# A change to a kernel

A Trainium2 kernel in raw Bass. Each change is traced through the code before it is run; then its result is given, and at the end why.

## The inputs

From the reference program:

~~~python
D_MODEL = 1024
BATCH = 1
SEQ = 256
DEPTH = 1
PLE_DIM = 256
HEAD_DIM = 64
D_MIX = D_MODEL
SB_HEADS = D_MIX // 2 // HEAD_DIM
RET_HEADS = D_MIX // 2 // HEAD_DIM
SB_WIDTH = SB_HEADS * HEAD_DIM
RET_WIDTH = RET_HEADS * HEAD_DIM
D_IN = 3 * SB_WIDTH + 4 * RET_WIDTH
Q_BLOCK = 128
RET_CHUNK = 128
ROPE_BASE = 10000.0
N_EXPERTS = 32
TOP_K = 4
D_EXPERT = D_MODEL
SWIGLU_LIMIT = 7.0
SWIGLU_ALPHA = 1.702
MOE_BLOCK = 128
EPS = 1e-6
DEPTH_2 = 2
CHUNK = 64
N_MIXERS = 2
N_LAYERS_A = (DEPTH_2 + 1) // 2
N_LAYERS_B = DEPTH_2 // 2
SGU_BLOCK = 128
SGU_WIDTH = 2 * D_MODEL
SGU_GROUPS = 16
SGU_GROUP_DIM = SGU_WIDTH // SGU_GROUPS
RWKV_HEAD_DIM = 64
RWKV_HEADS = D_MODEL // RWKV_HEAD_DIM
DECAY_LORA = 64
AAA_LORA = 64
MV_LORA = 32
GATE_LORA = 128
FFN_HIDDEN = 4 * D_MODEL
RMS_EPS = 1e-6
LN_EPS = 1e-5
GN_EPS = 64e-5
_drawn_inputs = setup_inputs
def setup_inputs(seed=0):
    out = dict(first_inputs(seed))
    for name, value in second_inputs(seed + 1).items():
        if name != "x":
            out[name + "_2"] = value
    return out
def setup_inputs(seed=0):
    import zlib
    import numpy as np
    out = dict(_drawn_inputs(seed))
    spreads = {}
    factors = {'sb_q_gain': 3.634,
     'sb_k_gain': 2.885,
     'b_up_gate': 5.627,
     'b_down': 6.476,
     'g_ple_norm': 8.0,
     'sgu_b_in_2': 6.988,
     'sgu_ln_g_2': 5.258,
     'sgu_ln_b_2': 8.0,
     'rwkv_w_lora_a_2': 8.0,
     'rwkv_w_lora_b_2': 8.0,
     'rwkv_a0_2': 7.311,
     'rwkv_k_k_2': 29.043,
     'rwkv_k_a_2': 5.419,
     'rwkv_ln_g_2': 6.317,
     'rwkv_ln_b_2': 28.106}
    for name, (base, spread) in spreads.items():
        noise = np.random.default_rng([zlib.crc32(name.encode()), seed]).standard_normal(out[name].shape)
        drawn = base * np.exp(spread * noise) if base else spread * noise
        out[name] = __import__('jax').numpy.asarray(drawn.astype(out[name].dtype))
    for name, factor in factors.items():
        out[name] = (out[name] * factor).astype(out[name].dtype)
    return out
~~~

## The kernel

This version passes the check below. Parts that the changes do not touch are left out, as marked.

~~~python
from contextlib import ExitStack
import numpy as np
import concourse.bass as bass
from concourse import mybir
F32 = mybir.dt.float32
F32R = mybir.dt.float32r
BF16 = mybir.dt.bfloat16
I32 = mybir.dt.int32
U32 = mybir.dt.uint32
ALU = mybir.AluOpType
ACT = mybir.ActivationFunctionType
AX = mybir.AxisListType
P = 128
T = 256
TC = T // P
D = 1024
KC = D // P
BANK = 512
HD = 64
HEADS = 8
PAIRS = HEADS // 2
# ... lines 22 to 26 left out
MAX_EXTRA = T * TOPK // (CAP + 1) + 1
# ... lines 28 to 35 stand in the diff
EPS = 1e-6
# ... lines 37 to 39 left out
RH = 16
# ... lines 41 to 59 left out
        self.sem, self.n = sem, 0
# ... lines 61 to 64 left out
class Core:
    def __init__(self, nc, dram, out, ctx):
# ... lines 67 to 75 left out
        self.xT = ctx.enter_context(nc.sbuf_tensor("xT", [P, KC, T], F32))
        self.ident = ctx.enter_context(nc.sbuf_tensor("ident", [P, P], F32))
        self.cols = ctx.enter_context(nc.sbuf_tensor("cols", [P, NCOLS], F32))
        self.diag = ctx.enter_context(nc.sbuf_tensor("diag", [P, TC, P], F32))
        self.stat = ctx.enter_context(nc.sbuf_tensor("stat", [P, 8], F32))
        self.banks = ctx.enter_context(nc.psum_tensor("banks", [P, 8, BANK], F32))
# ... lines 82 to 84 left out
    def dve_rstd(self, dve, ins, var, work=None):
# ... lines 86 to 94 left out
    def open_experts(self):
        self.experts = es = ExitStack()
        def sb(name, shape, dt=F32):
            return es.enter_context(self.nc.sbuf_tensor(name, shape, dt))
        def sem(name):
            self.expert_semaphores.append(self.nc.alloc_semaphore(name))
            return self.expert_semaphores[-1]
        self.expert_semaphores = []
        self.front = sb("front", [P, FRONT * SLOT])
        self.w_router = sb("w_router_sb", [P, KC, EXPERTS])
        self.b_router = sb("b_router_sb", [P, EXPERTS])
        self.upto = sb("upto", [P, P])
# ... lines 107 to 111 left out
        self.router_in, self.r_const_in, self.list_in, self.b_down_in = (sem(n) for n in (
            "router_in", "r_const_in", "list_in", "b_down_in"))
        self.up_in = [sem(f"up_in{q}") for q in range(UPS)]
        self.down_in = [sem(f"down_in{h}") for h in range(DOWNS)]
    def slot(self, i):
        return self.front[:, i * SLOT:(i + 1) * SLOT]
    def load_up(self, sp, e, q, slot=None, landed=None):
        sp.dma_start(slot or self.slot(UP_SLOT[q]), self.dram["w_up"][bass.ds(e * P, P), q * SLOT:(q + 1) * SLOT]).then_inc(
            landed or self.up_in[q], 16)
    def load_down(self, sp, e, h, slot=None, landed=None):
        sp.dma_start(slot or self.slot(DOWN_SLOT[h]), self.dram["w_down"][bass.ds(e * (2 * P) + h * P, P), :]).then_inc(
            landed or self.down_in[h], 16)
# ... lines 124 to 128 left out
        for tile, name in ((self.upto, "upto"), (self.number, "number"), (self.expert_no, "expert_no"),
                           (self.extra_col, "extra_col")):
# ... lines 131 to 148 left out
        at = COLS[name][0] + c
        return self.cols[:, at:at + n]
    def row(self, name):
        at, n = ROWS[name]
# ... lines 153 to 156 left out
    def __init__(self, core, es, tag, gain, xn, first_bank=0):
        self.core, self.gain, self.xn, self.b0 = core, gain, xn, first_bank
# ... lines 159 to 218 left out
        self.core, self.gain, self.b0 = core, gain, first_bank
# ... lines 220 to 251 left out
def keep_busy(c, bank, n):
    for i in range(n):
        c.nc.tensor.matmul(c.banks[:, bank, 0:P], c.ident[:, :], c.ident[:, :], start=True, stop=True)
def matmuls(nc, out, lhs, rhs, start=True, stop=True):
    n = len(lhs)
    for i in range(n):
        ins = nc.tensor.matmul(out, lhs[i], rhs[i], start=start and i == 0, stop=stop and i == n - 1)
    return ins
def mixer_stage(c):
# ... lines 261 to 269 left out
        x_part = [under.enter_context(nc.sbuf_tensor(f"m_x_{n}", [P, KC, T], F32R)) for n in ("hi", "lo")]
# ... lines 271 to 273 left out
    with ExitStack() as es:
        def sb(name, shape, dt=F32):
            return es.enter_context(nc.sbuf_tensor(f"m_{name}", shape, dt))
        def sem(name):
            return c.semaphore(f"m_{name}")
# ... lines 279 to 299 left out
        warm = sb("warm", [P, 1])
# ... lines 301 to 311 left out
        rstd, eps_sq = c.stat[:, 0:TC], c.stat[:, TC:2 * TC]
# ... lines 313 to 324 left out
        squared, squares_read, scaled, roped = (sem(n) for n in ("squared", "squares_read", "scaled", "roped"))
# ... lines 326 to 332 left out
        s_done, s_decayed, r_done = sem("s_done"), sem("s_decayed"), sem("r_done")
# ... lines 334 to 342 stand in the diff
            return slice(HD * (h % 2), HD * (h % 2) + HD)
        with nc.Block() as block:
            @block.sync
            def _(sp):
                sp.dma_start(c.ident[:, :], d["ident"]).then_inc(ident_in, 16)
# ... lines 348 to 352 left out
                def load(at):
                    s = ORDER[at]
                    sp.dma_start(raw[:, at % 2, :, :], w_in[:, :, s * HW:(s + 1) * HW]).then_inc(w_seg[at], 16)
# ... lines 356 to 375 left out
                sp.wait_ge(soft_done, PAIRS)
                sp.wait_ge(roped, 2)
                c.load_up(sp, 0, 0)
                sp.wait_ge(arg_done, PAIRS)
                c.load_up(sp, 0, 1)
# ... lines 381 to 389 stand in the diff
                def step(at, k):
# ... lines 391 to 432 left out
                def values(p):
# ... lines 434 to 444 left out
                    for h in heads:
                        ins = nc.tensor.matmul(out[h][:, 0:T], v[h][:, 0, :], w[h][:, 0:T], start=False, stop=True,
                                               skip_group_check=True)
                    ins.then_inc(y_done, 1)
                def retention_scores(p):
                    if p:
                        pe.wait_ge(s_decayed, p)
                    scores(Z_B, rkT, rqT, p, True).then_inc(s_done, 1)
                def retention_values(p):
                    pe.wait_ge(s_decayed, p + 1)
                    pe.wait_ge(v_centred, 1)
                    for h in (2 * p, 2 * p + 1):
                        s, v, at = scored[:, p % 2, h % 2, :], val[:, 1, :, h * HD:(h + 1) * HD], slice(
                            h * HD, (h + 1) * HD)
                        nc.tensor.matmul(c.banks[:, R_B, at], s[:, 0:P], v[:, 0, :], start=True, stop=True)
                        nc.tensor.matmul(c.banks[:, R_B + 1, at], s[:, P:T], v[:, 0, :], start=True, stop=False)
                        ins = nc.tensor.matmul(c.banks[:, R_B + 1, at], s[:, T:DIAG], v[:, 1, :], start=False,
# ... lines 462 to 474 stand in the diff
                for at in range(2):
                    for k in range(KC):
# ... lines 477 to 483 stand in the diff
                turn_heads(0, sb_turned)
# ... lines 485 to 511 left out
                pe.wait_ge(exp_done, PAIRS)
                pe.wait_ge(y_taken, PAIRS)
                turn_heads(2, r_turned)
                for k in range(KC):
# ... lines 516 to 518 left out
                    if k % 2:
                        retention_scores(k // 2)
                        if k >= 3:
# ... lines 522 to 530 stand in the diff
                        if i:
                            ins.then_inc(mixed, 1)
# ... lines 533 to 547 stand in the diff
                    pe.wait_ge(yb_taken, tc + 1)
                    project(tc, 1)
# ... lines 550 to 554 left out
            def _(pool):
                c.clear_spent()
                def low(at, *ks):
                    for k in ks:
                        low_part(pool, nc.gpsimd, at, k)
# ... lines 560 to 577 left out
                ins.then_inc(tables_done, 1)
# ... lines 579 to 591 stand in the diff
                    [P, TC * HEADS, HD]), ALU.add).then_inc(v_centred, 1)
# ... lines 593 to 599 left out
            def _(act):
# ... lines 601 to 633 left out
                def take_y(p):
                    act.wait_ge(y_done, p + 1)
                    nc.scalar.activation(yT[:, p, :], c.banks[:, Y_B + p % 2, 0:T], ACT.Copy).then_inc(y_taken, 1)
                def take_values(at, which):
                    act.wait_ge(w_used, (at + 1) * KC)
                    act.wait_ge(rstd_ready, 1)
                    for tc in range(TC):
                        nc.scalar.activation(val[:, which, tc, :], c.banks[:, proj(at, tc), :], ACT.Copy,
                                             scale=rstd[:, tc:tc + 1]).then_inc(v_taken, 1)
# ... lines 643 to 645 left out
                nc.scalar.activation(warm[:, :], allneg[:, 0:1], ACT.Sin)
# ... lines 647 to 653 stand in the diff
                high(0, KC - 2, KC - 1)
# ... lines 655 to 691 left out
                take_y(1)
                high(6, 5, 6)
# ... lines 694 to 701 stand in the diff
                for tc in range(TC):
                    nc.scalar.activation(gate[:, tc, :], c.banks[:, proj(6, tc), :], ACT.Silu,
                                         scale=rstd[:, tc:tc + 1]).then_inc(opened, 1)
                act.wait_ge(r_done, PAIRS)
                act.wait_ge(squares_read, 4)
                nc.scalar.activation(squares[:, :, :], c.banks[:, R_B:R_B + TC, :], ACT.Square).then_inc(r_squared, 1)
# ... lines 708 to 714 stand in the diff
                chain, vec = c.dve_chain, nc.vector
                def low(at, *ks):
                    for k in ks:
                        low_part(dve, vec, at, k)
# ... lines 719 to 722 left out
                def normed(at):
# ... lines 724 to 729 left out
                    last = vec.scalar_tensor_tensor(ssum[:, :, :], ssum[:, :, :], 1.0 / HD,
# ... lines 731 to 763 left out
                def angles():
# ... lines 765 to 785 left out
                    for f in range(2):
                        last = vec.tensor_scalar(angle[:, f, :, :], reduced[:, f, :, :], f * np.pi / 2, 3.1415925,
# ... lines 788 to 794 left out
                angles()
# ... lines 796 to 802 stand in the diff
                        low(0, k - 3)
# ... lines 804 to 812 left out
                chain(dve, vec.tensor_scalar(rstd, rstd, 1.0 / D, EPS, ALU.mult, ALU.add))
                c.dve_rstd(dve, vec.tensor_scalar(eps_sq, rstd, EPS, None, ALU.mult), rstd)
# ... lines 815 to 822 stand in the diff
                take_turned(0, 3, sb_turned, (gain_col[:, 0:1], gain_col[:, 1:2]))
# ... lines 824 to 868 left out
                for tc in range(TC):
# ... lines 870 to 876 stand in the diff
    COUNT, EXPERT_AT, BLOCK_AT = 0, 64, 128
    with c.experts, ExitStack() as es:
        def sb(name, shape, dt=F32):
            return es.enter_context(nc.sbuf_tensor(name, shape, dt))
        def sem(name):
# ... lines 882 to 890 stand in the diff
        ones = sb("ones", [P, P])
        nothing = sb("nothing", [1, BANK], BF16)
        logits = sb("logits", [P, TC, E])
# ... lines 894 to 897 left out
        gate = sb("gate", [P, TC, TOPK])
# ... lines 899 to 905 stand in the diff
# ... lines 906 to 916 left out
        hT = sb("hT", [P, BANK])
        rstd = c.stat[:, 0:TC]
        GLU, LIN, DOWN, TURN, SUM, IDLE = 0, 1, 2, 3, 4, 5
        TURN_X, LOGIT, RANK, EXTRA, GATES = 4, 0, 1, 6, 7
# ... lines 921 to 924 left out
# ... lines 925 to 931 stand in the diff
# ... lines 932 to 937 left out
        gathered, xs_ready, up_used, halves_read = (sem(n) for n in (
            "gathered", "xs_ready", "up_used", "halves_read"))
        rows_gathered, rows_taken = sem("rows_gathered"), sem("rows_taken")
        glu_ready, sig_ready, h_ready, h_turned, hT_ready = (sem(n) for n in (
# ... lines 942 to 947 stand in the diff
            eng.wait_ge(list_done, 1)
            return eng.value_load(work_list[0:1, 0:1], min_val=E, max_val=E + MAX_EXTRA)
        def times(i, m, a):
            if isinstance(i, tuple):
                n, one = i
                return n * (3 * m) + (one * m + a)
            return i * m + a
        with nc.Block() as block:
            @block.sync
            def _(sp):
                def load(e, n, at):
                    if n < UPS:
                        c.load_up(sp, e, n, slots[at], landed[at])
                    else:
# ... lines 962 to 990 stand in the diff
                    late_item(i, listed_at(sp, i + EXPERT_AT, E - 1))
                sp.wait_ge(down_used, DOWNS * (E - 1))
                c.next_embedding.load(sp)
            @block.gpsimd
            def _(pool):
                c.clear_spent()
                pool.wait_ge(c.router_in, 32)
# ... lines 998 to 1006 stand in the diff
                    nc.gpsimd.memset(spreadT[lo:lo + E, :], 0.0)
# ... lines 1008 to 1010 left out
                pool.wait_ge(xs_ready, 1)
# ... lines 1012 to 1015 left out
                for tc in range(TC):
                    pool.wait_ge(second_part, tc + 1)
                    nc.gpsimd.tensor_tensor(parts[:, 2, tc, :], rest[:, tc, :], parts[:, 1, tc, :],
                                            ALU.subtract).then_inc(third_part, 1)
            @block.tensor
            def _(pe):
                def fill(n):
                    for _ in range(n):
                        nc.tensor.matmul(c.banks[:, IDLE, 0:T], c.ident[:, :], c.x[:, 0, 0:T], start=True, stop=True)
                def first_gather():
                    pe.wait_ge(picked, 1)
                    for tc in range(TC):
                        for h in range(2):
                            ins = nc.tensor.matmul(
                                c.banks[CAP * h:CAP * (h + 1), DOWN, :].rearrange("s (p j) -> s p j", j=KC // 2),
# ... lines 1031 to 1040 left out
                def gather(n, first=False):
                    pe.wait_ge(picked, n + 1)
                    if first:
                        pe.wait_ge(third_part, TC)
                    for a in range(3):
                        for tc in range(TC):
                            for k in range(KC):
                                ins = nc.tensor.matmul(c.banks[:, TURN, k * CAP:(k + 1) * CAP],
                                                       parts[:, a, tc, k * P:(k + 1) * P], pick[:, tc, :],
                                                       start=a == 0 and tc == 0 and k == 0, stop=a == 2 and tc == TC - 1,
                                                       skip_group_check=True)
                    ins.then_inc(gathered, 1)
# ... lines 1053 to 1074 left out
                def open_sums():
# ... lines 1076 to 1078 left out
                    for i in range(2 * TC):
# ... lines 1080 to 1102 stand in the diff
                        for bank, h, at in quarters:
                            o = (k % 2) * 2 * D + at
                            ins = nc.tensor.matmul(c.banks[CAP * h:CAP * (h + 1), bank, :], xsT[:, k, :],
# ... lines 1106 to 1108 left out
                    pe.wait_ge(chosen_ready, times(i, 1, 1))
# ... lines 1110 to 1116 left out
                    pe.wait_ge(y_ready, times(i, 1, 1))
                    pe.wait_ge(spreadT_ready, times(i, 1, 1))
                    combine(False)
                    pe.wait_ge(spread_ready, times(i, 1, 1))
                    for tc in range(TC):
                        ins = nc.tensor.transpose(c.banks[:, DOWN, tc * P:(tc + 1) * P], spread[:, tc, :],
# ... lines 1123 to 1131 stand in the diff
                    ins.then_inc(h_turned, 1)
                    pe.wait_ge(hT_ready, times(i, 1, 2))
                    pe.wait_ge(spreadT_ready, times(i, 1, 2))
                    for k in range(KC):
# ... lines 1136 to 1139 left out
                        for h in range(2):
                            o = j * D + h * BANK
                            ins = nc.tensor.matmul(c.banks[CAP * h:CAP * (h + 1), DOWN, :], hT[:, at:at + CAP],
# ... lines 1143 to 1148 stand in the diff
                        ins = nc.tensor.transpose(c.banks[:, TURN_X + k // 2, at:at + P], c.x[:, tc, k * P:(k + 1) * P],
# ... lines 1150 to 1176 stand in the diff
                pe.wait_ge(flagged, 1)
                nc.tensor.matmul(c.banks[0:E3, EXTRA, 1:2], c.upto[0:E3, 0:E3], flag[:, :], start=True,
                                 stop=True).then_inc(placed, 1)
                fill(1)
# ... lines 1181 to 1188 stand in the diff
                    item(i, False)
# ... lines 1190 to 1196 left out
            def _(act):
                def item(i):
                    act.wait_ge(glu_ready, i + 1)
                    nc.scalar.activation(sig[:, :], glu[:, :], ACT.Sigmoid, scale=ALPHA).then_inc(sig_ready, 1)
                    act.wait_ge(spread_turned, i + 1)
                    nc.scalar.activation(spreadT[:, :], c.banks[:, DOWN, 0:T], ACT.Copy).then_inc(spreadT_ready, 1)
                    act.wait_ge(h_turned, i + 1)
                    nc.scalar.activation(hT[:, :], c.banks[:, TURN, :], ACT.Copy).then_inc(hT_ready, 1)
                    act.wait_ge(down_used, i * DOWNS + DOWNS)
                    nc.scalar.activation(y[:, :], c.banks[:, DOWN, :], ACT.Copy).then_inc(y_ready, 1)
                def first_of(tc):
                    c.act_chain(act, nc.scalar.activation(by_k(rest, tc), rows(c.x, tc), ACT.Copy,
                                                          scale=rstd[:, tc:tc + 1]))
                    nc.scalar.activation(parts[:, 0, tc, :], rest[:, tc, :], ACT.Copy).then_inc(first_part, 1)
                for s in (spreadT_ready, hT_ready, y_ready):
                    act.nop().then_inc(s, 1)
                nc.scalar.activation(squares[:, 1, :], c.x[:, 1, :], ACT.Square, accum_out=c.stat[:, 1:2]).then_inc(
                    squared, 1)
                for b in range(KC // 2):
# ... lines 1216 to 1221 stand in the diff
                act.wait_ge(negated, 1)
# ... lines 1223 to 1226 left out
                for i in range(3):
# ... lines 1228 to 1230 left out
                    nc.scalar.activation(bias_part[at, :], bias[at, :], ACT.Copy).then_inc(bias_split, 1)
                    if i == 0:
                        first_of(1)
# ... lines 1234 to 1239 stand in the diff
                with act.Fori(1, items) as i:
                    item(i)
            @block.vector
            def _(dve):
# ... lines 1244 to 1301 left out
                v.nop().then_inc(halves_read, 1)
# ... lines 1303 to 1306 left out
                v.nop().then_inc(root_done, 1)
                dve.wait_ge(c.router_in, 32)
# ... lines 1309 to 1315 stand in the diff
                    ins = v.max(top[:, tc, :], logits[:, tc, :])
# ... lines 1317 to 1380 left out
def embedding_stage(c):
# ... lines 1382 to 1386 left out
    with ExitStack() as es:
        def sb(name, shape, dt=F32):
            return es.enter_context(nc.sbuf_tensor(f"p_{name}", shape, dt))
        def sem(name):
            return c.semaphore(f"p_{name}")
        x_part = [sb(f"x_{n}", [P, KC, T], F32R) for n in ("hi", "lo")]
# ... lines 1393 to 1400 left out
        rstd, rstd_ready = c.stat[:, 0:TC], sem("rstd_ready")
# ... lines 1402 to 1404 left out
        def low(eng, vec, k):
            eng.wait_ge(w_high, k + 1)
            vec.tensor_tensor(w_part[1][:, k, :], w_raw[:, k, :], w_part[0][:, k, :], ALU.subtract).then_inc(
                w_low[k % 2], 1)
# ... lines 1409 to 1482 left out
        def sem(name):
            return c.semaphore(name)
        def sb(name, shape, dt=F32):
            return es.enter_context(nc.sbuf_tensor(name, shape, dt))
# ... lines 1487 to 1506 left out
        x_part = [sb(f"g_x_{n}", [P, KC, T], F32R) for n in ("hi", "lo")]
# ... lines 1508 to 1510 left out
        ones = sb("g_ones", [P, P])
        rstd = c.stat[:, 0:TC]
# ... lines 1513 to 1528 left out
        u_ready, s_done, y_ready, y_high, y_low = (sem(n) for n in (
            "u_ready", "gs_done", "g_y_ready", "g_y_high", "g_y_low"))
# ... lines 1531 to 1695 left out
                def low(j, k):
                    pool.wait_ge(w_high, KC * j + k + 1)
                    nc.gpsimd.tensor_tensor(w_part[1][:, k, :], raw[j % 2][:, k * BANK:(k + 1) * BANK],
                                            w_part[0][:, k, :], ALU.subtract).then_inc(w_low[1], 1)
# ... lines 1700 to 1715 left out
                def low(j, first=0, last=KC):
                    for k in range(first, last, 2):
                        dve.wait_ge(w_high, KC * j + k + 1)
                        v.tensor_tensor(w_part[1][:, k, :], raw[j % 2][:, k * BANK:(k + 1) * BANK],
                                        w_part[0][:, k, :], ALU.subtract).then_inc(w_low[0], 1)
# ... lines 1721 to 1819 left out
        def sem(name):
            self.semaphores.append(nc.alloc_semaphore(f"p_{name}"))
            return self.semaphores[-1]
# ... lines 1823 to 1829 left out
    def load(self, sp):
        d = self.dram
        w = d["w_ple_gate"].rearrange("(k p) n -> p k n", p=P)
        sp.dma_start(self.pT[:, :, :], d["pT"].rearrange("(k p) t -> p k t", p=P)).then_inc(self.proj_in, 16)
        sp.dma_start(self.w_proj[:, :, :], d["w_ple_proj"].rearrange("(k p) n -> p k n", p=P)).then_inc(self.proj_in, 16)
        for h in range(4):
            sp.dma_start(self.w_raw[:, 2 * h:2 * h + 2, :], w[:, 2 * h:2 * h + 2, :]).then_inc(self.gate_in[h], 16)
    def project(self, core, tc, n):
        PK = PLE // P
        return matmuls(core.nc, core.banks[:, 2 * tc + n, :], [self.pT[:, k, tc * P:(tc + 1) * P] for k in range(PK)],
                       [self.w_proj[:, k, n * BANK:(n + 1) * BANK] for k in range(PK)])
# ... lines 1841 to 1844 left out
        def sem(name):
            self.semaphores.append(nc.alloc_semaphore(f"g_{name}"))
            return self.semaphores[-1]
# ... lines 1848 to 1864 left out
        def sem(name):
            self.semaphores.append(nc.alloc_semaphore(f"f{layer}_{name}"))
            return self.semaphores[-1]
# ... lines 1868 to 1894 left out
        def sb(name, shape, dt=F32):
            return es.enter_context(nc.sbuf_tensor(f"f{layer}_{name}", shape, dt))
        def sem(name):
            return c.semaphore(f"f{layer}_{name}")
# ... lines 1899 to 1907 left out
        nothing = sb("nothing", [1, BANK], BF16)
# ... lines 1909 to 2085 left out
        def sb(name, shape, dt=F32):
            return es.enter_context(nc.sbuf_tensor(f"w_{name}", shape, dt))
        def sem(name):
            return c.semaphore(f"w_{name}")
# ... lines 2090 to 2198 left out
        sa_done, sa_ready, s_done, s_ready = ([sem(f"{n}{q}") for q in range(2)] for n in (
            "sa_done", "sa_ready", "s_done", "s_ready"))
# ... lines 2201 to 2208 left out
        SA_B, Y_B, ST_B = 0, (4, 5, 2, 3), 6
# ... lines 2210 to 2575 left out
                def project(tc):
                    pe.wait_ge(y_out, tc + 1)
                    for q in range(KC):
                        ins = nc.tensor.transpose(c.banks[:, ST_B + q // 4, (q % 4) * P:(q % 4 + 1) * P],
                                                  centred[:, tc, q * P:(q + 1) * P], c.ident[:, :])
                        if q % 4 == 3:
                            ins.then_inc(yT_done, 1)
                    pe.wait_ge(yT_taken, 2 * tc + 2)
                    for i in range(2):
                        matmuls(nc, c.banks[:, Y_B[2 * tc + i], :],
                                [yT[:, q, tc * P:(tc + 1) * P] for q in range(KC)],
                                [w_o[q // 4][:, q % 4, i * BANK:(i + 1) * BANK] for q in range(KC)]).then_inc(
                                    o_done, 1)
# ... lines 2589 to 2938 left out
        core = Core(nc, dram, out, ctx)
# ... lines 2940 to 2968 left out
def kernel(**a):
# ... lines 2970 to 3005 left out
# ... lines 3006 to 3012 stand in the diff
# ... lines 3013 to 3015 left out
~~~

## The check

Each version is built for the chip and then run in the instruction-level simulator with its race detector on. The run must end, and the outputs must be finite and agree with the reference within bounds. A version can fail by a data race, a semaphore race, a deadlock, NaN or inf, wrong values, a read of memory that it has not written, or a refusal by the build. The simulator fills memory that was never written with NaN and refuses most reads of bytes that still belong to an earlier tile.

## Change 1, to the kernel above

~~~diff
--- before.py
+++ after.py
@@ -28,8 +28,9 @@
 BLOCKS = T // CAP
 UPS, DOWNS, SLOT = 4, 2, 4096
 FRONT = UPS + DOWNS
-UP_SLOT, DOWN_SLOT = (5, 4, 0, 1), (2, 3)
+UP_SLOT, DOWN_SLOT = (5, 4, 1, 2), (3, 0)
 RING = FRONT + 3
+SPARE = RING
 LIST = 192
 LIMIT = 7.0
 ALPHA = 1.702
@@ -334,9 +335,10 @@
         opened, gate_ready = sem("opened"), sem("gate_ready")
         r_squared, yb_done, yb_turned, yb_taken, mixed = (sem(n) for n in (
             "r_squared", "yb_done", "yb_turned", "yb_taken", "mixed"))
-        TURN_B, Z_B, Y_B, R_B = 4, 4, 6, 6
+        X_B, TURN_B, Z_B, Y_B, R_B, BACK_B = 4, 0, 0, 2, 2, 4
+        OUT_B = (6, 0)
         def proj(at, tc):
-            return at % 2 * TC + tc
+            return (0, 2, 4, 6, 4, 6, 4)[at] + tc
         def pair_of_banks(b):
             return c.banks[:, b:b + 2, 0:DIAG]
         def half(h):
@@ -381,9 +383,9 @@
                 sp.wait_ge(w_used, SEGS * KC)
                 c.load_up(sp, 0, 2)
                 c.load_up(sp, 0, 3)
+                c.load_down(sp, 0, 1)
+                sp.wait_ge(s_done, PAIRS)
                 c.load_down(sp, 0, 0)
-                sp.wait_ge(s_done, PAIRS)
-                c.load_down(sp, 0, 1)
             @block.tensor
             def _(pe):
                 qT, kT, rqT, rkT = (qkT[:, i, :, :] for i in range(4))
@@ -462,13 +464,13 @@
                                                stop=True)
                     ins.then_inc(r_done, 1)
                 pe.wait_ge(ident_in, 16)
-                keep_busy(c, 0, 8)
+                keep_busy(c, 0, 14)
                 for k in range(KC):
                     if k % 4 == 0:
                         pe.wait_ge(x_in[k // 4], 16)
                     for tc in range(TC):
                         at = (k % 2) * T + tc * P
-                        ins = nc.tensor.transpose(c.banks[:, TURN_B + k // 2, at:at + P], c.x[:, tc, k * P:(k + 1) * P],
+                        ins = nc.tensor.transpose(c.banks[:, X_B + k // 2, at:at + P], c.x[:, tc, k * P:(k + 1) * P],
                                                   c.ident[:, :])
                     if k % 2:
                         ins.then_inc(turned, 1)
@@ -477,7 +479,6 @@
                         if at == 0:
                             pe.wait_ge(x_low, k + 1)
                         step(at, k)
-                pe.wait_ge(scaled, 1)
                 for k in range(KC):
                     step(2, k)
                 pe.wait_ge(scaled, 2)
@@ -522,9 +523,9 @@
                             retention_values(k // 2 - 1)
                     step(6, k)
                 retention_values(PAIRS - 1)
-                def project(tc, i):
-                    for n in range(2):
-                        ins = matmuls(nc, c.banks[:, proj(1 + tc, n), :],
+                def project(tc, i, ns=range(2)):
+                    for n in ns:
+                        ins = matmuls(nc, c.banks[:, OUT_B[tc] + n, :],
                                       [yT[:, 4 * i + k, tc * P:(tc + 1) * P] for k in range(4)],
                                       [w_out[i][:, k, n * BANK:(n + 1) * BANK] for k in range(4)],
                                       start=i == 0, stop=i == 1)
@@ -533,15 +534,16 @@
                 def turn_back(tc):
                     pe.wait_ge(yb_done, tc + 1)
                     for p in range(PAIRS):
-                        ins = nc.tensor.transpose(c.banks[:, TURN_B + tc, p * P:(p + 1) * P],
+                        ins = nc.tensor.transpose(c.banks[:, BACK_B + tc, p * P:(p + 1) * P],
                                                   yb[:, tc, p * P:(p + 1) * P], c.ident[:, :])
                     ins.then_inc(yb_turned, 1)
                 pe.wait_ge(w_out_in[0], 16)
                 pe.wait_ge(v_taken, 4)
                 project(0, 0)
+                project(1, 0, [0])
                 pe.wait_ge(opened, TC)
                 turn_back(0)
-                project(1, 0)
+                project(1, 0, [1])
                 turn_back(1)
                 pe.wait_ge(w_out_in[1], 16)
                 for tc in range(TC):
@@ -579,13 +581,22 @@
                 low(3, 3, 5, 7)
                 low(4, 1, 3, 5, 7)
                 low(5, 1, 3)
-                for p in range(PAIRS):
+                def mask_soft(p):
                     mask(soft[:, 2 * p:2 * p + 2, :], soft_done, soft_masked, p)
-                    if p < 2:
-                        low(5, 5 + 2 * p)
-                for p in range(PAIRS):
+                def mask_weight(p):
                     mask(weight[:, p % 2, :, :], exp_done, w_masked, p)
-                    low(6, 2 * p + 1)
+                mask_soft(0)
+                low(5, 5)
+                mask_soft(1)
+                mask_weight(0)
+                mask_soft(2)
+                mask_weight(1)
+                mask_soft(3)
+                low(5, 7)
+                mask_weight(2)
+                low(6, 1)
+                mask_weight(3)
+                low(6, 3, 5, 7)
                 pool.wait_ge(mean_ready, 1)
                 v3 = val[:, 1, :, :].rearrange("p c (h d) -> p (c h) d", h=HEADS)
                 nc.gpsimd.tensor_tensor(v3, v3, mean[:, :, :].rearrange("p c h -> p (c h)").unsqueeze(2).to_broadcast(
@@ -647,7 +658,7 @@
                 act.wait_ge(cols_in, 16)
                 for k in range(KC):
                     act.wait_ge(turned, k // 2 + 1)
-                    nc.scalar.activation(x_part[0][:, k, :], c.banks[:, TURN_B + k // 2, (k % 2) * T:(k % 2 + 1) * T],
+                    nc.scalar.activation(x_part[0][:, k, :], c.banks[:, X_B + k // 2, (k % 2) * T:(k % 2 + 1) * T],
                                          ACT.Copy, scale=c.col("g_mix", k)).then_inc(x_high, 1)
                     if k % 2 and k > 1:
                         high(0, k - 3, k - 2)
@@ -694,8 +705,8 @@
                 exponent(3)
                 take_y(2)
                 high(6, 7)
+                take_y(3)
                 take_values(5, 1)
-                take_y(3)
                 take_turned(2, 0, r_turned, (1.0, SCALE))
                 take_turned(2, 2, r_turned, (1.0, SCALE))
                 act.wait_ge(w_used, SEGS * KC)
@@ -708,7 +719,7 @@
                 for tc in range(TC):
                     act.wait_ge(yb_turned, tc + 1)
                     nc.scalar.activation(yT[:, PAIRS:2 * PAIRS, tc * P:(tc + 1) * P],
-                                         c.banks[:, TURN_B + tc, :].rearrange("p (a t) -> p a t", a=PAIRS),
+                                         c.banks[:, BACK_B + tc, :].rearrange("p (a t) -> p a t", a=PAIRS),
                                          ACT.Copy).then_inc(yb_taken, 1)
             @block.vector
             def _(dve):
@@ -796,7 +807,7 @@
                 dve.wait_ge(cols_in, 16)
                 for k in range(KC):
                     dve.wait_ge(x_high, k // 2 * 2 + 2)
-                    vec.scalar_tensor_tensor(x_part[1][:, k, :], c.banks[:, TURN_B + k // 2, (k % 2) * T:(k % 2 + 1) * T],
+                    vec.scalar_tensor_tensor(x_part[1][:, k, :], c.banks[:, X_B + k // 2, (k % 2) * T:(k % 2 + 1) * T],
                                              c.col("g_mix", k), x_part[0][:, k, :], ALU.mult,
                                              ALU.subtract).then_inc(x_low, 1)
                     if k % 2 and k > 1:
@@ -815,8 +826,9 @@
                 vec.tensor_scalar(gain_col[:, 0:1], c.col("sb_q"), SCALE, None, ALU.mult)
                 vec.tensor_copy(gain_col[:, 1:2], c.col("sb_k")).then_inc(rstd_ready, 1)
                 low(1, 4, 6)
+                low(2, 0)
                 normed(0)
-                low(2, 0, 2, 4, 6)
+                low(2, 2, 4, 6)
                 normed(1)
                 low(3, 0, 2, 4, 6)
                 take_turned(0, 1, sb_turned, (gain_col[:, 0:1], gain_col[:, 1:2]))
@@ -870,7 +882,7 @@
                     for n in range(2):
                         dve.wait_ge(mixed, 2 * tc + n + 1)
                         v = c.x[:, tc, n * BANK:(n + 1) * BANK]
-                        vec.tensor_tensor(v, v, c.banks[:, proj(1 + tc, n), :], ALU.add)
+                        vec.tensor_tensor(v, v, c.banks[:, OUT_B[tc] + n, :], ALU.add)
 def expert_stage(c):
     nc = c.nc
     E, E3 = EXPERTS, EXPERTS * (BLOCKS - 1)
@@ -882,9 +894,10 @@
             return c.semaphore(name)
         c.stage_semaphores += c.expert_semaphores
         y, number, work_list = c.y, c.number, c.work_list
-        more = sb("more_slots", [P, (RING - FRONT) * SLOT])
-        slots = [c.slot(i) for i in UP_SLOT + DOWN_SLOT] + [more[:, i * SLOT:(i + 1) * SLOT] for i in range(RING - FRONT)]
-        landed = c.up_in + c.down_in + [sem(f"slot_in{i}") for i in range(FRONT, RING)]
+        more = sb("more_slots", [P, (SPARE + 1 - FRONT) * SLOT])
+        slots = [c.slot(i) for i in UP_SLOT + DOWN_SLOT] + [more[:, i * SLOT:(i + 1) * SLOT]
+                                                              for i in range(SPARE + 1 - FRONT)]
+        landed = c.up_in + c.down_in + [sem(f"slot_in{i}") for i in range(FRONT, SPARE + 1)]
         squares = slots[RING - 1][:, 0:TC * D].rearrange("p (c n) -> p c n", c=TC)
         rest = c.xT[:, :, :].rearrange("p k t -> p (k t)").rearrange("p (c n) -> p c n", c=TC)
         parts = sb("parts", [P, 3, TC, D], BF16)
@@ -899,7 +912,10 @@
         gate_sum = sb("gate_sum", [P, TC])
         hit = sb("hit", [P, 2, TC, TOPK, E])
         gates = sb("gates", [P, TC, E])
-        chosen = sb("chosen", [P, TC, BLOCKS - 1, E])
+        chosen = sb("chosen", [P, TC, BLOCKS - 1, E], BF16)
+        ones16, upto16 = sb("ones16", [P, P], BF16), sb("upto16", [P, P], BF16)
+        pairs, stacked = sb("pairs", [P, 2 * E]), sb("stacked", [P, E])
+        warm = sb("warm", [P, 1])
         rank = sb("rank", [P, TC, E])
         spreadT = sb("spreadT", [2 * CAP, T])
         flag = sb("flag", [E3, 1])
@@ -925,7 +941,8 @@
         root_done, first_part, rest_done, second_part, third_part = (sem(n) for n in (
             "x_root_done", "first_part", "rest_done", "second_part", "third_part"))
         turned, by_act, squared = (sem(n) for n in ("x_turned", "x_by_act", "x_squared"))
-        router_gained = sem("router_gained")
+        router_gained, constants_ready, groups_done, groups_taken = (sem(n) for n in (
+            "router_gained", "constants_ready", "groups_done", "groups_taken"))
         routed, negated, exped, marked, ones_done, cleared = (sem(n) for n in (
             "routed", "negated", "exped", "marked", "ones_done", "cleared"))
         ranked, flagged, placed, spotted, listed, list_done = (sem(n) for n in (
@@ -942,6 +959,10 @@
             "glu_ready", "sig_ready", "h_ready", "h_turned", "hT_ready"))
         down_used, y_ready, chosen_ready, summed = (sem(n) for n in (
             "down_used", "e_y_ready", "chosen_ready", "summed"))
+        def lap_and_slot(load):
+            if load == RING:
+                return 0, SPARE
+            return divmod(load - (load > RING), RING)
         def listed_at(eng, at, top_value):
             return eng.value_load(work_list[0:1, bass.ds(at, 1)], min_val=0, max_val=top_value)
         def count(eng):
@@ -962,29 +983,34 @@
                         c.load_down(sp, e, n - UPS, slots[at], landed[at])
                 def item(n, one):
                     for s in range(FRONT):
-                        if not isinstance(n, int) or one > 1 or s > 2:
-                            ago, last = divmod(s - RING, FRONT)
+                        flat = FRONT * one + s
+                        if not isinstance(n, int) or flat > RING:
+                            back = RING if not isinstance(n, int) or flat > 2 * RING else RING + 1
+                            ago, last = divmod(s - back, FRONT)
                             if last < UPS:
                                 sp.wait_ge(up_used, n * (3 * UPS) + ((one + ago) * UPS + last + 1))
                             else:
                                 sp.wait_ge(down_used, n * (3 * DOWNS) + ((one + ago) * DOWNS + last + 1 - UPS))
-                        elif s == 2:
+                        if flat == RING:
+                            load(one, s, SPARE)
                             sp.wait_ge(root_done, 1)
-                        load(n * 3 + one, s, (FRONT * one + s) % RING)
+                            load(one, s - 1, RING - 1)
+                        elif flat != RING - 1:
+                            load(n * 3 + one, s, lap_and_slot(flat)[1])
                 def late_item(i, e):
                     for s in range(FRONT):
                         if s < UPS:
                             sp.wait_ge(up_used, i * UPS + (s + 1 - UPS))
                         else:
                             sp.wait_ge(down_used, i * DOWNS + (s - UPS + 1 - DOWNS))
-                        load(e, s, (FRONT + s) % RING)
+                        load(e, s, lap_and_slot(FRONT * (E - 1) + s)[1])
                 sp.dma_start(chooser[:, :], c.dram["chooser"]).then_inc(chooser_in, 16)
                 for i in range(3):
                     sp.dma_start(bias[i * E:(i + 1) * E, :], c.dram["b_up"]).then_inc(bias_in, 16)
-                for one in (1, 2, 3):
+                for one in range(1, 7):
                     item(0, one)
-                with sp.Fori(1, (E - 2) // 3) as n:
-                    for one in (1, 2, 3):
+                with sp.Fori(1, (E - 5) // 3) as n:
+                    for one in (4, 5, 6):
                         item(n, one)
                 items = count(sp)
                 with sp.Fori(E - 1, items) as i:
@@ -998,9 +1024,16 @@
                 nc.gpsimd.tensor_tensor(c.w_router[:, :, :], c.w_router[:, :, :],
                                         c.col("g_ffn", 0, KC).unsqueeze(2).to_broadcast([P, KC, E]),
                                         ALU.mult).then_inc(router_gained, 1)
+                nc.gpsimd.tensor_tensor(pairs[:, :], c.ident[:, 0:2 * E], c.ident[:, 2 * E:4 * E], ALU.add)
                 pool.drain()
-                nc.gpsimd.memset(ones[:, :], 1.0).then_inc(ones_done, 1)
+                nc.gpsimd.tensor_tensor(stacked[:, :], pairs[:, 0:E], pairs[:, E:2 * E], ALU.add)
+                nc.gpsimd.memset(ones16[:, :], 1.0)
+                pool.wait_ge(c.r_const_in, 64)
+                nc.gpsimd.tensor_copy(upto16[:, :], c.upto[:, :])
+                nc.gpsimd.memset(ones[:, :], 1.0)
                 pool.drain()
+                pool.nop().then_inc(constants_ready, 1)
+                pool.nop().then_inc(ones_done, 1)
                 for lo in (E, CAP + E):
                     nc.gpsimd.memset(y[lo:lo + E, :], 0.0)
                     pool.drain()
@@ -1080,23 +1113,23 @@
                         nc.tensor.matmul(c.banks[:, SUM + i, :], nothing[:, 0:P], nothing[:, :], start=True, stop=False)
                     pe.wait_ge(c.b_down_in, 32)
                 def weights(i, n):
-                    one = i[1] if isinstance(i, tuple) else 0 if isinstance(i, int) else 1
-                    lap, at = divmod(FRONT * one + n, RING)
+                    one = i[1] if isinstance(i, tuple) else i if isinstance(i, int) else E - 1
+                    lap, at = lap_and_slot(FRONT * one + n)
                     if isinstance(i, tuple):
                         pe.wait_ge(landed[at], i[0] * 32 + 16 * (lap + 1))
                     elif isinstance(i, int):
-                        pe.wait_ge(landed[at], 16)
+                        pe.wait_ge(landed[at], 16 * (lap + 1))
                     else:
-                        pe.wait_ge(landed[at], i * 16 + 16 * (lap + 1 + 2 * ((E - 2) // 3) - (E - 1)))
+                        pe.wait_ge(landed[at], i * 16 + 16 * (lap + 1 - (E - 1)))
                     return slots[at]
                 def item(i, first):
                     pe.wait_ge(xs_ready, times(i, 1, 1))
                     pe.wait_ge(halves_read, times(i, 1, 1))
                     quarters = [(bank, h, bank * D + h * BANK) for bank in (GLU, LIN) for h in range(2)]
                     for k in range(KC):
-                        if first and k == 3:
+                        if first and k == 6:
                             finish_list()
-                        if first and k == 5:
+                        if first and k == 7:
                             turn_gates()
                         if k % 2 == 0:
                             up = weights(i, k // 2)
@@ -1123,9 +1156,11 @@
                                                   c.ident[:, :])
                     ins.then_inc(spread_turned, 1)
                     pe.wait_ge(hT_ready, times(i, 1, 1))
-                    gather(times(i, 1, 1), first)
+                    if not first:
+                        gather(times(i, 1, 1))
                     pe.wait_ge(h_ready, times(i, 1, 1))
-                    pe.wait_ge(xs_ready, times(i, 1, 2))
+                    if not first:
+                        pe.wait_ge(xs_ready, times(i, 1, 2))
                     for j in range(KC // 2):
                         ins = nc.tensor.transpose(c.banks[:, TURN, j * P:(j + 1) * P],
                                                   act_h[:, j:BANK:KC // 2], c.ident[:, :])
@@ -1143,6 +1178,8 @@
                                                    down[:, o:o + BANK], start=k == 0, stop=k == KC - 1)
                         if j == KC // 2 - 1:
                             ins.then_inc(down_used, 1)
+                    if first:
+                        gather(1, True)
                 for k in range(KC):
                     for tc in range(TC):
                         at = (k % 2) * T + tc * P
@@ -1150,27 +1187,34 @@
                                                   c.ident[:, :])
                     if k % 2:
                         ins.then_inc(turned, 1)
+                fill(1)
                 pe.wait_ge(router_gained, 1)
                 for k in range(KC):
                     pe.wait_ge(by_act, k // 2 + 1)
-                    for tc in range(TC):
-                        ins = nc.tensor.matmul(c.banks[:, LOGIT, tc * E:(tc + 1) * E], c.xT[:, k, tc * P:(tc + 1) * P],
-                                               c.w_router[:, k, :], start=k == 0 and tc == 0, stop=k == KC - 1,
-                                               skip_group_check=True)
+                    lo = k % 4 * E
+                    ins = nc.tensor.matmul(c.banks[lo:lo + E, LOGIT, 0:T], c.w_router[:, k, :], c.xT[:, k, :],
+                                           start=k < 4, stop=k >= 4)
+                ins.then_inc(groups_done, 1)
+                fill(1)
+                pe.wait_ge(constants_ready, 1)
+                pe.wait_ge(groups_taken, 1)
+                for tc in range(TC):
+                    ins = nc.tensor.matmul(c.banks[:, TURN, tc * E:(tc + 1) * E], hT[:, tc * P:(tc + 1) * P],
+                                           stacked[:, :], start=True, stop=True)
                 ins.then_inc(routed, 1)
                 pe.wait_ge(c.r_const_in, 64)
                 pe.wait_ge(ones_done, 1)
-                fill(3)
+                fill(4)
                 pe.wait_ge(marked, 1)
                 for tc in range(TC):
                     out = c.banks[:, RANK, tc * E:(tc + 1) * E]
                     if tc:
-                        nc.tensor.matmul(out, ones[:, :], chosen[:, 0, 0, :], start=True, stop=False)
-                    ins = nc.tensor.matmul(out, c.upto[:, :], chosen[:, tc, 0, :], start=not tc, stop=True)
+                        nc.tensor.matmul(out, ones16[:, :], chosen[:, 0, 0, :], start=True, stop=False)
+                    ins = nc.tensor.matmul(out, upto16[:, :], chosen[:, tc, 0, :], start=not tc, stop=True)
                 ins.then_inc(ranked, 1)
                 for tc in range(TC):
                     ins = nc.tensor.matmul(c.banks[0:E3, EXTRA, 0:1], chosen[:, tc, :, :].rearrange("p b e -> p (b e)"),
-                                           ones[:, 0:1], start=tc == 0, stop=tc == 1)
+                                           ones16[:, 0:1], start=tc == 0, stop=tc == 1)
                 ins.then_inc(ranked, 1)
                 fill(1)
                 first_gather()
@@ -1181,8 +1225,10 @@
                 turn_first()
                 fill(1)
                 item(0, True)
-                with pe.Fori(0, (E - 2) // 3) as n:
-                    for one in (1, 2, 3):
+                for one in (1, 2, 3):
+                    item(one, False)
+                with pe.Fori(0, (E - 5) // 3) as n:
+                    for one in (4, 5, 6):
                         item((n, one), False)
                 items = count(pe)
                 with pe.Fori(E - 1, items) as i:
@@ -1216,6 +1262,8 @@
                     act.wait_ge(turned, b + 1)
                     nc.scalar.activation(c.xT[:, 2 * b:2 * b + 2, :].rearrange("p k t -> p (k t)"),
                                          c.banks[:, TURN_X + b, :], ACT.Copy).then_inc(by_act, 1)
+                act.wait_ge(groups_done, 1)
+                nc.scalar.activation(hT[:, 0:T], c.banks[:, LOGIT, 0:T], ACT.Copy).then_inc(groups_taken, 1)
                 act.wait_ge(root_done, 1)
                 act.wait_ge(routed, 1)
                 first_of(0)
@@ -1234,6 +1282,7 @@
                     if i < TC:
                         act.wait_ge(rest_done, i + 1)
                         nc.scalar.activation(parts[:, 1, i, :], rest[:, i, :], ACT.Copy).then_inc(second_part, 1)
+                nc.scalar.activation(warm[:, :], rstd[:, 0:1], ACT.Sigmoid)
                 act.wait_ge(gates_taken, 1)
                 item(0)
                 items = count(act)
@@ -1309,7 +1358,7 @@
                 dve.wait_ge(c.r_const_in, 64)
                 dve.wait_ge(routed, 1)
                 for tc in range(TC):
-                    ins = v.scalar_tensor_tensor(logits[:, tc, :], c.banks[:, LOGIT, tc * E:(tc + 1) * E],
+                    ins = v.scalar_tensor_tensor(logits[:, tc, :], c.banks[:, TURN, tc * E:(tc + 1) * E],
                                                  rstd[:, tc:tc + 1], c.b_router[:, :], ALU.mult, ALU.add)
                 chain(dve, ins)
                 for tc in range(TC):
@@ -3006,7 +3055,7 @@
     }
     arrays.update(shape_constants())
     arrays = {n: np.ascontiguousarray(v) for n, v in arrays.items()}
-    nc = bacc.Bacc("TRN2", target_bir_lowering=False, num_devices=1)
+    nc = bacc.Bacc("TRN2", target_bir_lowering=False, num_devices=1, dynamic_dma_scratch_size=1024)
     dram = {n: nc.dram_tensor(f"in_{n}", v.shape, mybir.dt.from_np(v.dtype), kind="ExternalInput").ap()
             for n, v in arrays.items()}
     out = nc.dram_tensor("out_y", (1, T, D), F32, kind="ExternalOutput").ap()
~~~

### Trace

1. The diff, in order.
- Slots: `UP_SLOT`/`DOWN_SLOT` permuted over front slots 0..5; `SPARE = RING` = 9.
- Mixer banks: X_B=4, TURN_B=Z_B=0, Y_B=R_B=2, BACK_B=4, OUT_B=(6,0); `proj` by table.
- Mixer SP: down half 1 is loaded before half 0.
- Mixer PE: `keep_busy` 14, `scaled` >= 1 wait dropped, `project` split by n.
- Mixer Pool: masks and `low` parts reordered.
- Mixer ACT and DVE: bank names, `take_y(3)` earlier, `low(2, 0)` earlier.
- Expert SBUF: a tenth slot, bf16 `chosen`, `ones16`, `upto16`, `pairs`, `stacked`, `warm`.
- Expert semaphores: `constants_ready`, `groups_done`, `groups_taken`.
- Expert SP and PE: `lap_and_slot`, new load order, new loop splits.
- Pool: constants built.
- PE: first gather moved, `fill(1)` twice in the router, logits by four column groups, bf16 rank matmuls, `fill(4)`.
- ACT: copy of group sums to `hT`, warm Sigmoid. DVE: logits read from TURN.
- Build: `dynamic_dma_scratch_size=1024`.

2. Mixer, segments 0 to 3. `proj` gives banks 0/1, 2/3, 4/5, 6/7. The x transposes use X_B + k//2 = 4..7. Does segment 2 write bank 4 before its readers finish? Segment 0 waits `x_low` up to 8, and DVE increments `x_low` only after reading the bank, itself after `x_high` from ACT. By k = 7 both readers of banks 4..7 have finished. The dropped `scaled` >= 1 wait guarded banks 0/1, which segment 2 no longer touches. That removal closes.

3. Mixer tail. `project(0, 0)` writes banks 6, 7, the home of segment 5, after `v_taken` >= 4. `project(1, 0, [0])` writes bank 0, the scores' home; `retention_values(3)` earlier waited `s_decayed` >= 4, so the scores were read. `turn_back(0)` writes bank 4 after `opened` >= 2, when the gate has left banks 4/5. R_B = 2 follows `y_taken` >= 4, and `take_y(3)` now precedes `take_values(5, 1)` on ACT. The waits before segments 4 to 6 are in left-out lines, so those reuses stay open.

4. The ring, by load number. Loads 0..7 take slots 0..7. At flat 8 (one=1, s=2) nothing is loaded. At flat 9, `load(1, 3, SPARE)` goes first, then `root_done`, then load 8 into slot 8, whose bytes also hold `squares`. Flat 10: s=4, back=10, divmod(-6, 6) = (-1, 0), so `up_used` >= 1, which frees load 0; `lap_and_slot(10)` = (1, 0), and PE waits 32. Flat 18: one=3, s=0, divmod(-10, 6) = (-2, 2), `up_used` >= 7, which is load 8 and slot 8. Flat 19: back=9, divmod(-8, 6) = (-2, 4), `down_used` >= 3, which is load 10 in slot 0. The first trips hold.

5. Middle and end of the ring. SP covers items 1..6 unrolled, then n = 1..8 with one = 4, 5, 6: items 7..30. PE covers 0..3, then n = 0..8: items 4..30. Three items are 18 loads, two laps, matching `i[0] * 32`. At item 31, flat 186 gives divmod(185, 9) = (20, 5); the threshold is 31*16 + 16*(21 - 31) = 336 = 21*16. The counts agree.

6. New router operands. For k = 0..7, lo = 0, 32, 64, 96, twice. `start=k < 4` clears one 32-partition quadrant each, and the k >= 4 matmuls add there. The Trainium skill's PSUM page gives the zero region as bank times quadrants, so groups do not clear each other. `stacked[p, e]` is 1 where p % 32 = e, because `pairs` adds the two 64-column halves of `ident` and `stacked` adds the two 32-column halves, with a drain between. Then `hT.T @ stacked` sums four groups. PE waits `constants_ready` and `groups_taken`. LOGIT is bank 0, TURN is bank 3; DVE reads TURN after `routed`. `chosen` holds marks of 0 or 1 and bf16 carries them exactly. The values are sound.

7. The first gather. With first=True, `gather(1, True)` runs after the down matmuls instead of before `h_ready`, and writes TURN. TURN's transposed h was copied by ACT before `hT_ready` >= 2, which PE waited for. This closes.

8. The inserted `fill(1)` after the x transposes. Its body is `nc.tensor.matmul(c.banks[:, IDLE, 0:T], c.ident[:, :], c.x[:, 0, 0:T], start=True, stop=True)`, and IDLE = 5. The transposes write `c.banks[:, TURN_X + k // 2, at:at + P]` with TURN_X = 4: k=0,1 bank 4; k=2,3 bank 5; k=4,5 bank 6; k=6,7 bank 7. Does ACT finish with bank 5 before the fill?

9. The PE order is: 16 transposes, with `turned` to 1, 2, 3, 4; then `fill(1)`; then `router_gained`; only then `pe.wait_ge(by_act, k // 2 + 1)`. ACT does `act.wait_ge(turned, b + 1)` and copies `c.banks[:, TURN_X + b, :]`, all 512 columns, into `c.xT`, incrementing `by_act`. For b = 1 that is bank 5, all four quadrants. ACT may start at `turned` = 2 and has a Square of 1024 elements and bank 4 ahead of it. Nothing on PE between the transposes and the fill waits for `by_act` >= 2.

10. Could another edge order them? `turned` points from PE to ACT only. Transposes of banks 6 and 7 wait on nothing from ACT. Formerly the first fill came after all `by_act` waits up to 4, and `root_done`/`routed` lie later still. The second new `fill(1)` also follows `by_act` >= 4 and is safe. The first has neither wait. If it lands before ACT's copy, columns 0:256 of bank 5, which are transposed chunk k=2, become token rows of x, spoiling `xT[:, 2, :]`; if it overlaps, the PSUM page calls a TensorE write beside a ScalarE read of one bank and quadrant a collision.

11. Space: one slot adds 4096 fp32 = 16 KiB per partition, while the scratch falls to 1 KiB from the 16 KiB the Trainium skill's SBUF page names. The full total cannot be formed. `warm` reads `rstd`, and ACT waited `root_done` before it.

12. Weighing. The ring, the router arithmetic and the visible mixer reuses hold. The unordered pair on bank 5, PE's first new fill against ACT's copy for b = 1, exists on every schedule. Unseen space limits and mixer waits are lesser risks. The forecast is a data race reported in the expert stage's router prologue.

Verdict before the run: it fails with a data race (chance of passing: 5 in 100).

### Result

The version failed with a data race.

~~~text
PsumBankConflict: PSUM bank conflict (core 0): Activation READ(banks) and the earlier PE WRITE(banks) both use PSUM bank 5, partitions 0-31, and nothing orders them: the earlier instruction is PE instruction #559 and engine Activation is only synchronized with PE instructions through #550.
Prior Instruction I-1862 :  PE Matmult out=[dt.float32@banks_set+2560:[[4096, 128], [1, 256]]] in=[dt.float32@x_set:[[2048, 128], [1, 256]], dt.float32@ident_set:[[128, 128], [1, 128]]] start_tensor_calc=True stop_tensor_calc=True tile_size=(128, 128) tile_position=(0, 0) 
Current Instruction I-3035 : ACT Activation wait:S[x_turned_2]>=2 out=[dt.float32@xT_set+512:[[2048, 128], [1, 512]]] in=[dt.float32@banks_set+2560:[[4096, 128], [1, 512]], 0, 1, 0] func=ActivationFunctionType.Copy  update:S[x_by_act_2]++1
~~~

## Trying a fix

Steps 8 to 10 found this fault. PE #559 is the first new `fill(1)`, eight transposes and itself past #550, the transpose behind `x_turned_2` >= 2; its bank 5 is still read by Activation's I-3035. A repair must make that fill wait for `by_act` >= 2, the copy for b = 1.

~~~diff
--- before.py
+++ after.py
@@ -1188,4 +1188,5 @@
                     if k % 2:
                         ins.then_inc(turned, 1)
+                pe.wait_ge(by_act, IDLE - TURN_X + 1)
                 fill(1)
                 pe.wait_ge(router_gained, 1)
~~~

The wait is for 2, the count ACT reaches once it has copied bank 5, so the fill's write follows the read. No cycle arises: ACT's copy needs only `turned` >= 2, which PE has already issued, and the loop below waits for 4 anyway. The other fills follow that loop. Left over are faults the first one may have hidden: the moved gather against left-out DVE lines, the ring's loops, and the embedding's memory. Passing is likelier than not. Chance of passing: 77 in 100.

The patched version passed the check.

The run confirms that the wait on `by_act` clears the conflict and that the rest passes the check; the patched version was not run on a chip. The patch cures the fault by ordering the fill after the read. It gives up an overlap: the logit matmuls of k = 0 and 1 now also wait for the copy for b = 1. By the code, placing the fill inside the loop, after the wait of k = 2, would keep it; that was not run. The word "must" in the try was too strict: a fill that writes a bank on which no other engine's access is left unordered needs no wait on `by_act`.

## Why change 1 failed

Two engines that touch one PSUM bank and quadrant need an order between them; the message asks for it, and the Trainium skill's PSUM page agrees. Before the change, the loop's `by_act` waits stood ahead of the first fill.

On a chip the result could be wrong: a write before the copy replaces values, and an overlap raises `PSUM_COLLISION` and mostly spoils the read. Which happens there is not run.

The trace in hindsight. Steps 8 to 10 decided it and hold: the inserted fill, its bank, and the absence of a `by_act` wait before it. Step 3 left the reuse before segments 4 to 6 open and step 11 left the space total open; the patched version keeps those lines, and the check objects to neither.

To carry over. When an instruction that writes PSUM is inserted or moved, a dummy matmul included, list the reads and writes that other engines make on the same bank and quadrants around that point, and find for each the wait that orders it before or after the write.
